# A change to a kernel

A Trainium2 kernel in raw Bass for eight cores. Each change is traced through the code before it is run; then its result is given, and at the end why.

## The inputs

From the reference program:

~~~python
D_MODEL = 1024
BATCH = 16
SEQ = 2048
DEPTH = 2
DEC_BATCH = 8
DEC_SEQ = 64
PAST_LEN = 4096
CHUNK = 64
W_A = D_MODEL
W_B = D_MODEL
W_C = D_MODEL
CONV_A = 3
CONV_B = 31
MLP_CHUNK = 128
C_GROUPS = 8
C_GROUP_DIM = W_C // C_GROUPS
N_BRANCH = 3
EPS = 1e-6
SPLITS = [W_A, W_A, W_A, W_A, 2 * W_B, W_B, W_C, W_C, W_C, D_MODEL, D_MODEL, D_MODEL]
PROJ_DIM = sum(SPLITS)
SPLIT_IDX = [int(i) for i in np.cumsum(SPLITS)[:-1]]
kernel_name = "parallel_conv_gmlp_stream_step"
def setup_inputs(seed: int = 0) -> dict:
    key = jax.random.key(seed)
    ks = jax.random.split(key, 20)
    nrm = lambda k, s: jax.random.normal(k, s, jnp.float32)
    return {
        "x_prompt": nrm(ks[0], (BATCH, SEQ, D_MODEL)),
        "x_sample": nrm(ks[1], (DEC_BATCH, DEC_SEQ, D_MODEL)),
        "cache_conv_a": nrm(ks[2], (DEPTH, DEC_BATCH, CONV_A - 1, W_A)),
        "cache_conv_b": nrm(ks[3], (DEPTH, DEC_BATCH, CONV_B - 1, W_B)),
        "norm_g": 1.0 + 0.05 * nrm(ks[4], (DEPTH, D_MODEL)),
        "w_in": nrm(ks[5], (DEPTH, D_MODEL, PROJ_DIM)) * D_MODEL ** -0.5,
        "conv_a_w": nrm(ks[6], (DEPTH, CONV_A, W_A)) * CONV_A ** -0.5,
        "conv_b_w": nrm(ks[7], (DEPTH, CONV_B, W_B)) * CONV_B ** -0.5,
        "conv_b_b": 0.02 * nrm(ks[8], (DEPTH, W_B)),
        "ln_b_g": 1.0 + 0.05 * nrm(ks[9], (DEPTH, W_B)),
        "ln_b_b": 0.02 * nrm(ks[10], (DEPTH, W_B)),
        "ln_c_g": 1.0 + 0.05 * nrm(ks[11], (DEPTH, W_C)),
        "ln_c_b": 0.02 * nrm(ks[12], (DEPTH, W_C)),
        "w_s": nrm(ks[13], (DEPTH, C_GROUPS, MLP_CHUNK, MLP_CHUNK)) * MLP_CHUNK ** -0.5,
        "b_s": 1.0 + 0.1 * nrm(ks[14], (DEPTH, C_GROUPS, MLP_CHUNK)),
        "gate_b": 0.02 * nrm(ks[15], (DEPTH, N_BRANCH, D_MODEL)),
        "w_branch": nrm(ks[16], (DEPTH, N_BRANCH, W_A, D_MODEL)) * W_A ** -0.5,
        "w_out": nrm(ks[17], (DEPTH, D_MODEL, D_MODEL)) * D_MODEL ** -0.5,
        "final_g": 1.0 + 0.05 * nrm(ks[18], (D_MODEL,)),
    }
~~~

## The kernel

This version passes the check below. Parts that the changes do not touch are left out, as marked.

~~~python
import numpy as np
from contextlib import ExitStack
import concourse.bass as bass
import concourse.mybir as mybir
from concourse.bass_utils import run_bass_kernel_spmd
F32 = mybir.dt.float32
BF16 = mybir.dt.bfloat16
AF = mybir.ActivationFunctionType
ALU = mybir.AluOpType
D = 1024
DEPTH = 2
EPS = 1e-6
KA = 3
KB = 31
HB = KB - 1
NSLOT = 4
NTMP = 10
NPROD = 4
NBLK = 34
TPREP = 1
B2AT = 6
VAT = 2
PATF = (0,)
PATL = (2, 1, 3)
CROOM = -1.0
R_CBB, R_LBG, R_LBB, R_CA, R_NG, R_FG = 0, 1, 2, 3, 6, 7
R_HALF = 8
R_GB, R_LCG, R_CB = 8, 11, 12
NROW = 12 + KB
class Sched:
    ENG = ("pe", "act", "dve", "pool", "sp")
    def __init__(self):
        self.streams = {e: [] for e in self.ENG}
        self.count = {e: 0 for e in self.ENG}
        self.known = {e: {} for e in self.ENG}
        self.last_w = {}
        self.readers = {}
        self.lane_n = {}
        self.free = {e: 0.0 for e in self.ENG}
        self.fin = {}
        self.pipe = 0.0
        self.fill = {}
        self.infill = False
        self.horizon = 0.0
        self.idle = []
    def est(self, reads, writes=()):
        t = 0.0
        for r in reads:
            w = self.last_w.get(r)
            if w is not None:
                t = max(t, self.fin[(w[0], w[1])])
        for r in writes:
            w = self.last_w.get(r)
            if w is not None:
                t = max(t, self.fin[(w[0], w[1])])
            for key, (val, src) in self.readers.get(r, {}).items():
                t = max(t, self.fin[(key, val)])
        return t
    def op(self, eng, fn, reads=(), writes=(), lane=None, cost=0.1, pipe=0.0):
        is_dma = lane is not None
        if eng in self.fill and not self.infill:
            self.infill = True
            self.horizon = self.est(reads, writes) - 0.5
            while self.horizon > self.free[eng] and self.fill[eng]():
                pass
            self.infill = False
        deps = {}
        def add(tok):
            if tok is None:
                return
            key, val, src = tok
            if src is not None and src == eng and not is_dma and eng == "pe":
                return
            if deps.get(key, 0) < val:
                deps[key] = val
        for r in reads:
            add(self.last_w.get(r))
        for w in writes:
            add(self.last_w.get(w))
            for key, (val, src) in self.readers.get(w, {}).items():
                add((key, val, src))
        if is_dma:
            n = self.lane_n.get(lane, 0)
            if n > 0:
                add((("dma", lane), 16 * n, None))
            self.lane_n[lane] = n + 1
            tok = (("dma", lane), 16 * (n + 1), None)
            inc = (("dma", lane), 16)
        else:
            self.count[eng] += 1
            tok = (eng, self.count[eng], eng)
            inc = (eng, 1)
        start = self.free[eng]
        for key, val in deps.items():
            start = max(start, self.fin[(key, val)] + 0.05)
        if eng == "pe" and start > self.free[eng] + 0.05:
            self.idle.append((start, start - self.free[eng], tuple(writes)[:1], max((self.fin[d], d) for d in deps.items())))
        self.free[eng] = start + cost
        if is_dma:
            self.pipe = max(self.pipe, start + cost) + pipe
            self.fin[(tok[0], tok[1])] = self.pipe + 2.0
        else:
            self.fin[(tok[0], tok[1])] = start + cost + (0.2 if eng == "pe" else 0.1)
        waits = []
        kn = self.known[eng]
        for key, val in deps.items():
            if kn.get(key, 0) < val:
                kn[key] = val
                waits.append((key, val))
        for r in reads:
            d = self.readers.setdefault(r, {})
            if d.get(tok[0], (0, None))[0] < tok[1]:
                d[tok[0]] = (tok[1], tok[2])
        for w in writes:
            self.last_w[w] = tok
            self.readers[w] = {}
        self.streams[eng].append((waits, fn, inc))
        return tok
    def barrier(self):
        allk = {}
        for e in self.ENG:
            if self.count[e] > 0:
                allk[e] = self.count[e]
        for lane, n in self.lane_n.items():
            allk[("dma", lane)] = 16 * n
        for e in self.ENG:
            waits = []
            kn = self.known[e]
            for key, val in allk.items():
                if key == e and e == "pe":
                    continue
                if kn.get(key, 0) < val:
                    kn[key] = val
                    waits.append((key, val))
            if waits:
                self.streams[e].append((waits, None, None))
class Free:
    def __init__(self, n):
        self.q = list(range(n))
    def get(self):
        assert self.q, "none left"
        return self.q.pop(0)
    def put(self, i):
        assert i not in self.q
        self.q.append(i)
def tile_plan(n_seq, seq_len, samp_len):
# ... lines 147 to 163 left out
def build_program(n_seq, seq_len, samp_len=64):
# ... lines 165 to 167 left out
    def din(name, shape):
        return nc.dram_tensor(name, list(shape), F32, kind="ExternalInput").ap()
    def dout(name, shape):
        return nc.dram_tensor(name, list(shape), F32, kind="ExternalOutput").ap()
# ... lines 172 to 186 left out
    wall = nc.dram_tensor("wall", [DEPTH, NBLK, 128, 4096], BF16, kind="Internal").ap()
    x1 = nc.dram_tensor("x1", [ntok * D], F32, kind="Internal").ap()
    S = Sched()
    es = ExitStack()
    with es:
        def sb(name, shape, dt):
            return es.enter_context(nc.sbuf_tensor(name, list(shape), dt))
# ... lines 194 to 199 left out
        mT = sb("mT", (128, 8, 512), BF16)
        co = sb("co", (128, 8, 512), F32)
        gluT = sb("gluT", (128, 8, HB + 512), BF16)
        xn = sb("xn", (128, 8, 512), F32)
        xr = sb("xr", (128, 4096), F32)
        pacc = sb("pacc", (128, 2, 512), F32)
        tmp_t = sb("tmp_t", (128, NTMP, 512), F32)
        prod = sb("prod", (128, NPROD, 512), F32)
        tT = sb("tT", (128, 2, KA - 1 + 512), F32)
# ... lines 209 to 222 left out
        ps = es.enter_context(nc.psum_tensor("ps", [128, 4096], F32))
        gv = xr[:, :].rearrange("p (s n) -> p s n", s=4)
        xb = xr[:, :].rearrange("p (c n) -> p c n", c=8)
        banks = Free(8)
        tmps = Free(NTMP)
        def B(b, n, rows=128):
            return ps[0:rows, b * 512:b * 512 + n]
        def PB(b):
            return (("ps", b),)
        def TM(t):
            return (("tmp", t),)
        def width(ap):
            n = 1
            for d in ap.shape[1:]:
                n *= d
            return n
        tset = [None]
        SETS = {AF.Gelu_apprx_tanh: "g", AF.Silu: "s", AF.Ln: "l", AF.Exp: "l"}
        def ACT(out, in_, func, reads, writes, **kw):
            c = 0.055 + 0.000833 * width(out)
            if "scale" in kw or "bias" in kw:
                c += 0.12
            if "accum_out" in kw:
                c += 0.2
            want = SETS.get(func)
            if func == AF.Tanh and tset[0] not in ("g", "s"):
                want = "g"
            if want is not None and want != tset[0]:
                c += 1.29
                tset[0] = want
            S.op("act", lambda e: e.activation(out=out, in_=in_, func=func, **kw), reads=reads, writes=writes, cost=c)
        def ecost(eng, out, ptr):
            if eng == "pool":
                return 0.03 + 0.00234 * width(out)
            return 0.067 + 0.00104 * width(out) + (0.06 if ptr else 0.0)
        def TT(out, in0, in1, op, reads, writes, eng="dve"):
            S.op(eng, lambda e: e.tensor_tensor(out=out, in0=in0, in1=in1, op=op), reads=reads, writes=writes,
                 cost=ecost(eng, out, False))
        def STT(out, in0, scalar, in1, op0, op1, reads, writes):
            S.op("dve", lambda e: e.scalar_tensor_tensor(out=out, in0=in0, scalar=scalar, in1=in1, op0=op0, op1=op1),
                 reads=reads, writes=writes, cost=ecost("dve", out, not isinstance(scalar, float)))
        def TS(out, in0, s1, op0, reads, writes, s2=None, op1=None, eng="dve"):
            c = ecost(eng, out, not isinstance(s1, float))
            if op1 is None:
                S.op(eng, lambda e: e.tensor_scalar(out=out, in0=in0, scalar1=s1, scalar2=None, op0=op0),
                     reads=reads, writes=writes, cost=c)
            else:
                S.op(eng, lambda e: e.tensor_scalar(out=out, in0=in0, scalar1=s1, scalar2=s2, op0=op0, op1=op1),
                     reads=reads, writes=writes, cost=c)
        def COPY(out, in_, reads, writes, eng="dve"):
            S.op(eng, lambda e: e.tensor_copy(out=out, in_=in_), reads=reads, writes=writes, cost=0.15)
        def DMA(out, in_, reads, writes, lane, eng="sp", pipe=0.75):
            if eng != "sp":
                lane = eng + "_" + lane
            S.op(eng, lambda e: e.dma_start(out=out, in_=in_), reads=reads, writes=writes, lane=lane, cost=0.6, pipe=pipe)
        def PE(fn, reads, writes, cost, more=False):
            if not more:
                for w in writes:
                    lw = S.last_w.get(w)
                    assert not (lw is not None and lw[2] == "pe" and not S.readers.get(w)), ("PSUM overwrite", w)
            S.op("pe", fn, reads=reads, writes=writes, cost=cost)
        def pcol(l, c, r):
            return par[:, l, c, r:r + 1]
        now = [0]
        dues = []
        dseq = [0]
        chains = []
        def later(n, fn):
            dseq[0] += 1
            dues.append((now[0] + n, dseq[0], fn))
        def run_due():
            while True:
                ready = [d for d in dues if d[0] <= now[0]]
                if not ready:
                    return
                ready.sort(key=lambda d: (d[0], d[1]))
                for d in ready:
                    dues.remove(d)
                for d in ready:
                    d[2]()
        class Chain:
            def __init__(self, gen, name):
                self.gen = gen
                self.name = name
                self.cond = None
                self.done = False
                self.step()
                chains.append(self)
            def step(self):
                try:
                    self.cond = next(self.gen)
                except StopIteration:
                    self.done = True
            def ready(self):
                c = self.cond
                if callable(c):
                    return c()
                eng, reads, writes = c
                e = S.est(reads, writes)
                T = S.free["pe"]
                if eng == "pe":
                    return e + 3.0 <= T
                return e <= max(T, S.free[eng]) and S.free[eng] <= T + 1.0
            def finish(self):
                while not self.done:
                    if callable(self.cond) and not self.cond():
                        ok = False
                        for ch in list(chains):
                            if ch is not self and not ch.done and (not callable(ch.cond) or ch.cond()):
                                ch.step()
                                ok = True
                                break
                        assert ok, self.name
                        continue
                    self.step()
                if self in chains:
                    chains.remove(self)
        def advance():
            for ch in list(chains):
                n = 0
                while n < 4 and not ch.done and ch.ready():
                    ch.step()
                    n += 1
                if ch.done:
                    chains.remove(ch)
        def fillers():
            S.infill = True
            S.horizon = S.free["pe"]
            for e in ("act", "dve", "pool"):
                while S.free[e] < S.free["pe"] - 0.3 and S.fill[e]():
                    pass
            S.infill = False
        def tick():
            now[0] += 1
            run_due()
            ring_pump()
            store_pump()
            advance()
            fillers()
        def flush():
            while dues:
                now[0] += 1
                run_due()
# ... lines 366 to 369 left out
        W_PHASE = {"B1": 0, "V": 4, "M": 6, "UZ": 18, "O": 22, "A": 24, "B2": 32}
        def blk_id(key):
            return W_PHASE[key[0]] + key[1]
        raw = set()
        def emit_load(n):
            idx, l, key = plan[n]
            b = blk_id(key)
            s = n % NSLOT
            if ("wall", l, b) not in S.last_w:
                raw.add(n)
                gate = (("xn", 1),) if n < NSLOT else ()
                DMA(wring[:, s, :], wblk[l, b], gate, (("w", s),), "w%d" % s, eng="pool", pipe=7.2)
            else:
                DMA(wring[:, s, :], wall[l, b], (("wall", l, b), ("wh", l, b)), (("w", s),), "w%d" % s, pipe=3.03)
        def ring_pump():
            while ring["next"] < len(plan) and ring["next"] < ring["use"] + NSLOT and ring["next"] - NSLOT not in live:
                n = ring["next"]
                if ("wall", plan[n][1], blk_id(plan[n][2])) not in S.last_w and n >= NSLOT:
                    if S.est((), (("w", n % NSLOT),)) + 2.0 > S.free["pe"]:
                        return
                emit_load(ring["next"])
                ring["next"] += 1
        def store(n):
            l, b = plan[n][1], blk_id(plan[n][2])
            if n in raw and ("wall", l, b) not in S.last_w and use_no[n] >= store_no[b]:
                DMA(wall[l, b], wring[:, n % NSLOT, :], (("w", n % NSLOT),), (("wall", l, b),), "ws%d" % (n % NSLOT),
                    pipe=3.03)
        def store_pump():
            for n in range(max(ring["use"], NSLOT), ring["next"]):
                if S.est((("w", n % NSLOT),)) <= S.free["pe"]:
                    store(n)
# ... lines 401 to 414 left out
        def wdone(idx, key):
            live.discard(slot_of[(idx, key)])
            ring_pump()
        def wtile(s, t, kk):
            return wring[:, s, (t * 8 + kk) * 128:(t * 8 + kk + 1) * 128]
        def proj(s, t, b, NT, rhs, reads):
            def f(e):
                ins = None
                for kk in range(8):
                    ins = e.matmul(B(b, NT), lhsT=wtile(s, t, kk), rhs=rhs(kk), start=(kk == 0), stop=(kk == 7))
                return ins
            PE(f, tuple(reads) + (("w", s),), PB(b), 8 * NT * 0.000422)
        def H(it):
            return it["n"] % 2
        def hread(it):
            return tuple(("hT", H(it), c) for c in range(8))
        def hproj(it, s, t, b, fine=False):
            h = H(it)
            NT = it["NT"]
            if fine:
                for kk in range(8):
                    def f(e, kk=kk):
                        return e.matmul(B(b, NT), lhsT=wtile(s, t, kk), rhs=hT[:, h, kk, 0:NT], start=(kk == 0),
                                        stop=(kk == 7))
                    PE(f, (("hT", h, kk), ("w", s)), PB(b), NT * 0.000422, more=(kk > 0))
                return
            proj(s, t, b, NT, lambda kk: hT[:, h, kk, 0:NT], hread(it))
        def xview(ap, it):
            c0, NT = it["col"], it["NT"]
            return ap[c0 * D:(c0 + NT) * D].rearrange("(p c n) -> p c n", p=128, c=8)
        def bsum_mm(k, NT, b):
            def f(e):
                e.matmul(B(b, NT), lhsT=ones[:, :], rhs=hl[:, k, 0, 0:NT], start=True, stop=False)
                return e.matmul(B(b, NT), lhsT=ones[:, :], rhs=hl[:, k, 1, 0:NT], start=False, stop=True)
            PE(f, (("hl", k, 0), ("hl", k, 1), "ones"), PB(b), 2 * NT * 0.000422)
        lock = [False]
        def free_lock():
            return not lock[0]
        def hi_lo(src, res, NT, k, eng):
            yield ("act", res, (("hl", k, 0),))
            ACT(hl[:, k, 0, 0:NT], src, AF.Copy, res, (("hl", k, 0),))
            yield (eng, (("hl", k, 0),), (("hl", k, 1),))
            TT(hl[:, k, 1, 0:NT], src, hl[:, k, 0, 0:NT], ALU.subtract, res + (("hl", k, 0),), (("hl", k, 1),), eng=eng)
        def rms_stats(it, xt, xname, eng, ok=None):
            NT = it["NT"]
            if ok is not None:
                yield lambda: ok(0)
            acc = tmps.get()
            for c in range(8):
                if ok is not None:
                    yield lambda c=c: ok(c)
                yield ("act", ((xname, c),), ())
                if c == 0:
                    ACT(tmp_t[:, acc, 0:NT], xt[:, c, 0:NT], AF.Square, ((xname, c),), TM(acc))
                else:
                    t = tmps.get()
                    ACT(tmp_t[:, t, 0:NT], xt[:, c, 0:NT], AF.Square, ((xname, c),), TM(t))
                    yield (eng, TM(t), ())
                    TT(tmp_t[:, acc, 0:NT], tmp_t[:, acc, 0:NT], tmp_t[:, t, 0:NT], ALU.add, TM(acc) + TM(t), TM(acc),
                       eng=eng)
                    tmps.put(t)
            yield ("act", TM(acc), ())
            yield free_lock
            lock[0] = True
            for y in hi_lo(tmp_t[:, acc, 0:NT], TM(acc), NT, 0, eng):
                yield y
            tmps.put(acc)
            yield ("pe", (("hl", 0, 1),), ())
            yield lambda: len(banks.q) >= 3
# ... lines 484 to 490 left out
        def load_x(dst, dname, src, res, it, ok=None, aft=None):
            v = xview(src, it)
            NT = it["NT"]
            for c in range(8):
                rd = () if res is None else ((res, it["t"], c),)
                if aft is not None:
                    rd += (aft,)
                if ok is not None:
                    yield lambda c=c: ok(c)
                yield ("sp", rd, ((dname, c),))
                DMA(dst[:, c, 0:NT], v[:, c, :], rd, ((dname, c),), "%sl%d" % (dname, c))
        def norm(it, eng, ok, okm, okl=None, src=None, aft=None):
            l, NT, h = it["l"], it["NT"], H(it)
# ... lines 504 to 511 left out
            for c in range(8):
                yield ("dve", ((xname, c),) + PB(b), (("hT", h, c),))
                STT(hT[:, h, c, 0:NT], xt[:, c, 0:NT], pcol(l, c, R_NG), B(b, NT), ALU.mult, ALU.mult,
                    ((xname, c), "par") + PB(b), (("hT", h, c),))
            banks.put(b)
        def resid(it, ok):
            yield ok
            for y in load_x(xb, "xr", xin if it["l"] == 0 else x1, None if it["l"] == 0 else "x1", it):
                yield y
        def final(it, eng):
            l, NT = it["l"], it["NT"]
            if l < DEPTH - 1:
                v = xview(x1, it)
                for c in range(8):
                    yield lambda c=c: it["o_n"] > c
                    yield ("sp", (("xr", c),), ())
                    DMA(v[:, c, :], xb[:, c, 0:NT], (("xr", c),), (("x1", it["t"], c),), "xs%d" % c)
                return
            for y in rms_stats(it, xb, "xr", eng, lambda c: it["o_n"] > c):
# ... lines 531 to 533 left out
            for c in range(8):
                yield ("dve", PB(b), ())
                STT(xb[:, c, 0:NT], xb[:, c, 0:NT], pcol(l, c, R_FG), B(b, NT), ALU.mult, ALU.mult,
                    (("xr", c), "par") + PB(b), (("xr", c),))
                yield ("sp", (("xr", c),), ())
                DMA(v[:, c, :], xb[:, c, 0:NT], (("xr", c),), (("yo", it["t"], c),), "xs%d" % c)
            banks.put(b)
        def conv_w(it):
            return sum(n for _, n, _ in it["segs"]) + HB * (len(it["segs"]) - 1)
        def glu_in(j, k, W):
            return gluT[:, j, k:k + W]
        def lnb(it):
            l, W = it["l"], it["cw"]
            e = "pool"
            prev = None
            for n in range(8):
                yield lambda n=n: len(it["fin"]) > n
                j = it["fin"][n]
                yield ("act", (("co", j),), ())
                t = tmps.get()
                ACT(tmp_t[:, t, 0:W], co[:, j, 0:W], AF.Square, (("co", j),), TM(t))
                if n == 0:
                    prev = (j, t)
                    continue
                yield (e, TM(t), ())
                if n == 1:
                    yield lambda: "vch" in it and it["vch"].done
                    yield (e, TM(t), ())
                    j0, t0 = prev
                    TT(acc_s[:, 0, 0:W], co[:, j0, 0:W], co[:, j, 0:W], ALU.add, (("co", j0), ("co", j)), (("acc", 0),), eng=e)
                    TT(acc_s[:, 1, 0:W], tmp_t[:, t0, 0:W], tmp_t[:, t, 0:W], ALU.add, TM(t0) + TM(t), (("acc", 1),), eng=e)
                    tmps.put(t0)
                else:
                    TT(acc_s[:, 0, 0:W], acc_s[:, 0, 0:W], co[:, j, 0:W], ALU.add, (("acc", 0), ("co", j)), (("acc", 0),), eng=e)
                    TT(acc_s[:, 1, 0:W], acc_s[:, 1, 0:W], tmp_t[:, t, 0:W], ALU.add, (("acc", 1),) + TM(t), (("acc", 1),), eng=e)
                tmps.put(t)
            yield ("act", (("acc", 1),), ())
            yield free_lock
            lock[0] = True
            for k in range(2):
                for y in hi_lo(acc_s[:, k, 0:W], (("acc", k),), W, k, "dve"):
                    yield y
            yield ("pe", (("hl", 0, 1), ("hl", 1, 1)), ())
            yield lambda: len(banks.q) >= 4
            bm = banks.get()
            bsum_mm(0, W, bm)
            bq = banks.get()
            bsum_mm(1, W, bq)
            lock[0] = False
            yield ("act", PB(bm), ())
            t = tmps.get()
            ACT(tmp_t[:, t, 0:W], B(bm, W), AF.Square, PB(bm), TM(t))
            yield ("dve", TM(t) + PB(bq), ())
            STT(B(bq, W), B(bq, W), EPS, tmp_t[:, t, 0:W], ALU.add, ALU.subtract, PB(bq) + TM(t), PB(bq))
            tmps.put(t)
            TS(B(bq, W), B(bq, W), EPS, ALU.max, PB(bq), PB(bq))
            yield ("act", PB(bq), ())
            ACT(B(bq, W), B(bq, W), AF.Ln, PB(bq), PB(bq))
            ACT(B(bq, W), B(bq, W), AF.Exp, PB(bq), PB(bq), scale=-0.5)
            for j in range(8):
                yield ("dve", (("co", j),) + PB(bm), ())
                TT(co[:, j, 0:W], co[:, j, 0:W], B(bm, W), ALU.subtract, (("co", j),) + PB(bm), (("co", j),))
                yield ("dve", (("co", j),) + PB(bq), ())
                TT(co[:, j, 0:W], co[:, j, 0:W], B(bq, W), ALU.mult, (("co", j),) + PB(bq), (("co", j),))
            banks.put(bm)
            banks.put(bq)
            for j in range(8):
                yield ("act", (("co", j),), ())
                ACT(co[:, j, 0:W], co[:, j, 0:W], AF.Silu, (("co", j), "par"), (("co", j),), scale=pcol(l, j, R_LBG),
                    bias=pcol(l, j, R_LBB))
        dq = []
        def gate(it, j):
            return j in it["co_ok"]
        def dve_chain(it, chs):
            l, W = it["l"], it["cw"]
            bk = [banks.get() for _ in chs]
            for ci, (j, ks) in enumerate(chs):
                k = ks[0]
                kw = dict(bias=pcol(l, j, R_CBB)) if k == 0 else {}
                ACT(B(bk[ci], W), glu_in(j, k, W), AF.Identity if k == 0 else AF.Copy, (("glu", j), "par"), PB(bk[ci]),
                    scale=pcol(l, j, R_CB + k), **kw)
            n = max(len(c[1]) for c in chs)
            for i in range(1, n):
                for ci, (j, ks) in enumerate(chs):
                    if i >= len(ks):
                        continue
                    k, b = ks[i], bk[ci]
                    rd = (("glu", j), "par")
                    if i == len(ks) - 1:
                        yield (j, PB(b))
                        STT(co[:, j, 0:W], glu_in(j, k, W), pcol(l, j, R_CB + k), B(b, W), ALU.mult, ALU.add,
                            rd + PB(b), (("co", j),))
                    else:
                        yield (PB(b),)
                        STT(B(b, W), glu_in(j, k, W), pcol(l, j, R_CB + k), B(b, W), ALU.mult, ALU.add,
                            rd + PB(b), PB(b))
            for b in bk:
                banks.put(b)
            for j, ks in chs:
                it["fin"].append(j)
        def dve_rest(it):
            l, W = it["l"], it["cw"]
            sh = it["sh"]
            bk = {}
            def more(j):
                return sh[j]["hi"] >= max(sh[j]["lo"], 1)
            while more(6) or more(7):
                for j in (7, 6):
                    if not more(j):
                        continue
                    yield (PB(bk[j]) if j in bk else (),)
                    if not more(j):
                        continue
# ... lines 647 to 649 left out
                    if j not in bk:
                        b = bk[j] = banks.get()
                        sh[j]["two"] = True
                        ACT(B(b, W), glu_in(j, k, W), AF.Copy, rd, PB(b), scale=pcol(l, j, R_CB + k))
                    else:
                        b = bk[j]
                        STT(B(b, W), glu_in(j, k, W), pcol(l, j, R_CB + k), B(b, W), ALU.mult, ALU.add,
                            rd + PB(b), PB(b))
            for j in (7, 6):
                if j in bk:
                    yield (j, "part", (("pacc", j - 6),))
                    TT(co[:, j, 0:W], pacc[:, j - 6, 0:W], B(bk[j], W), ALU.add, (("pacc", j - 6),) + PB(bk[j]),
                       (("co", j),))
                    banks.put(bk[j])
                    it["fin"].append(j)
        forced = [False]
        def fill_dve():
# ... lines 667 to 690 left out
        def pool_job(it, js):
            sh = {j: dict(lo=0, hi=KB - 1, two=False) for j in js}
            if 7 in js:
                it["sh"] = sh
            pq.append(dict(it=it, js=js, sh=sh, turn=0, adds=[]))
        def pool_over(job):
            return not job["adds"] and all(c["lo"] > c["hi"] for c in job["sh"].values())
        def pool_part(it, j):
            c = it["sh"][j]
            if c["lo"] <= c["hi"]:
                return False
            return not any(job["it"] is it and a[0] == j for job in pq for a in job["adds"])
        def late(eng, reads, writes):
            return not forced[0] and S.est(reads, writes) > max(S.free[eng], S.horizon)
        def fill_act():
            while pq and pool_over(pq[0]):
# ... lines 707 to 733 left out
            kw = dict(bias=pcol(l, j, R_CBB)) if k == 0 else {}
            ACT(out, glu_in(j, k, W), AF.Identity if k == 0 else AF.Copy, (("glu", j), "par"), res,
                scale=pcol(l, j, R_CB + k), **kw)
            c["lo"] += 1
            job["turn"] ^= 1
            return True
        def fill_pool():
# ... lines 741 to 746 left out
            W = it["cw"]
# ... lines 748 to 755 left out
            acc, ares = pacc[:, ci, 0:W], (("pacc", ci),)
            out, ores = (co[:, j, 0:W], (("co", j),)) if full else (acc, ares)
            TT(out, acc, prod[:, p, 0:W], ALU.add, ares + (("prod", p),), ores, eng="pool")
            if full:
                it["fin"].append(j)
            return True
        S.fill["dve"] = fill_dve
# ... lines 763 to 768 left out
            def left():
                return any(job["it"] is it for job in dq) or any(job["it"] is it and not pool_over(job) for job in pq)
# ... lines 771 to 779 left out
        def halo_b(it, prev):
# ... lines 781 to 788 left out
            for (t0, n, kind) in it["segs"]:
                if kind == "s":
                    TS(gluT[:, :, off:off + HB], chal_f[:, l], 2.0, ALU.mult, ("chal",) + allg, allg, eng="pool")
                off += HB + n
        def seg_offs(it, h):
            out = []
            off = 0
            for (t0, n, kind) in it["segs"]:
                out.append((t0, n, kind, off))
                off += h + n
            return out
        def b1_init(it, prev):
            it["cw"] = conv_w(it)
            it["fin"] = []
            it["m_done"] = False
            it["co_ok"] = set(range(8)) if prev is None else set()
        def b1_jobs(it, j):
            if j == 1:
                dq.append(dict(it=it, chs=[(0, list(range(KB))), (1, list(range(KB)))]))
            elif j == 3:
                pool_job(it, (2, 3))
            elif j == 5:
                dq.append(dict(it=it, chs=[(4, list(range(KB))), (5, list(range(KB)))]))
            elif j == 7:
                pool_job(it, (6, 7))
                dq.append(dict(it=it, chs=None))
                it["lnb"] = Chain(lnb(it), "lnb%d" % it["n"])
        def b1_block(it, q, s, done, aside=False):
            NT = it["NT"]
            for j in (2 * q, 2 * q + 1):
# ... lines 819 to 822 left out
                hproj(it, s, (j % 2) * 2 + 1, b2)
                if j % 2 == 1 and done is not None:
                    wdone(*done)
                t = tmps.get()
                ACT(tmp_t[:, t, 0:NT], B(b2, NT), AF.Tanh, PB(b2), TM(t), scale=0.5)
                banks.put(b2)
                def ev(j=j, b1=b1, t=t):
                    for (t0, n, kind, off) in seg_offs(it, HB):
                        dst = yb[:, j, t0:t0 + n] if aside else gluT[:, j, off + HB:off + HB + n]
                        STT(dst, tmp_t[:, t, t0:t0 + n], 1.0,
                            ps[:, b1 * 512 + t0:b1 * 512 + t0 + n], ALU.add, ALU.mult, TM(t) + PB(b1),
                            (("yb" if aside else "glu", j),))
                        if it["end"]:
                            gi = 0 if kind == "p" else 1
                            e0 = t0 + n - HB
                            STT(gfin[:, gi, j, :], tmp_t[:, t, e0:e0 + HB], 1.0,
                                ps[:, b1 * 512 + e0:b1 * 512 + e0 + HB], ALU.add, ALU.mult, TM(t) + PB(b1),
                                (("gfin", gi),))
                    tmps.put(t)
                    banks.put(b1)
                    if not aside:
# ... lines 844 to 846 left out
        def b1_swap(it, prev):
            yield lambda: not any(job["it"] is prev for job in dq) and \
                all(job["it"] is not prev or pool_over(job) for job in pq)
            halo_b(it, prev)
            NT = it["NT"]
            for j in range(8):
                yield ("sp", (("yb", j),), (("glu", j),))
                DMA(gluT[:, j, HB:HB + NT], yb[:, j, 0:NT], (("yb", j),), (("glu", j),), "sw%d" % j, pipe=0.5)
                b1_jobs(it, j)
        def ya_swap(it):
            NT = it["NT"]
            for j in range(8):
                yield ("sp", (("m", j),), (("ya", j),))
                DMA(ya[:, j, 0:NT], mT[:, j, 0:NT], (("m", j),), (("ya", j),), "sy%d" % j, pipe=0.5)
        def ph_B1(it, prev):
            l, idx = it["l"], it["n"]
# ... lines 863 to 868 left out
            if it["end"]:
                def fin():
                    for gi, dst in ((0, nbp[l, it["q"]]), (1, nbs[l])):
                        if gi == 0 or len(it["segs"]) > 1:
                            g = gfin[:, gi].rearrange("p a b -> p (a b)")
                            TS(g, g, 0.5, ALU.mult, (("gfin", gi),), (("gfin", gi),), eng="pool")
                            DMA(dst, g, (("gfin", gi),), (("nb", l, it["q"], gi),), "ob%d" % gi)
                later(3, fin)
        def ph_B1two(it, it2, cn):
            halo_b(it, None)
# ... lines 879 to 882 left out
            for who, q in tuple((w, q) for w in range(2) for q in range(4)):
                if who:
                    cn.finish()
                    store(q)
                else:
# ... lines 888 to 890 left out
        def ph_V(it):
# ... lines 892 to 899 left out
            SR = tuple(("st", q) for q in range(6))
# ... lines 901 to 903 left out
                    def f(e, b=b, hf=hf, c0=c0, rows=rows):
                        ins = None
                        for kk in range(8):
                            ins = e.matmul(B(b, 512, rows), lhsT=hT[:, h, kk, c0:c0 + rows],
                                           rhs=wring[:, sV[hf], kk * 512:(kk + 1) * 512], start=(kk == 0), stop=(kk == 7))
                        return ins
# ... lines 910 to 916 left out
            def c4(q):
                return st[:, q:q + 4]
            def apply(s, c0, rows, kind):
# ... lines 920 to 922 left out
                if kind == "s":
                    ac = acc_s[:, :, :].rearrange("p a n -> p (a n)")
                    ar = (("acc", 0), ("acc", 1))
                    ACT(gv[0:rows, s, :], gv[0:rows, s, :], AF.Identity, g + (SR[4], SR[5]), g, scale=sc, bias=bi)
                    yield lambda: it["pv"] is None or it["pv"]["lnb"].done
                    yield ("sp", (), ar)
                    DMA(ac[0:rows, :], lcg_in[l].partition_broadcast(rows), (), ar, "gb")
                    yield ("dve", ar + g, ())
                    TT(gv[0:rows, s, :], gv[0:rows, s, :], ac[0:rows, :], ALU.mult, g + ar, g)
                    yield ("sp", (), ar)
                    DMA(ac[0:rows, :], lcb_in[l].partition_broadcast(rows), (), ar, "gb")
                    yield ("dve", ar + g, ())
                    TT(gv[0:rows, s, :], gv[0:rows, s, :], ac[0:rows, :], ALU.add, g + ar, g)
                    yield ("sp", g, ())
                    DMA(nvs[l], gv[0:rows, s, :], g, (("nvs", l),), "ov")
            def stats():
                for s, (c0, rows, kind) in enumerate(chunks):
# ... lines 940 to 943 left out
                yield ("pool", (SR[0], SR[1], SR[2]), ())
                TT(c4(S0), c4(S0), c4(S1), ALU.add, (SR[0], SR[1]), (SR[0],), eng="pool")
                TS(c4(S0), c4(S0), -1.0 / D, ALU.mult, (SR[0],), (SR[0],), eng="pool")
                TT(c4(MM), c4(S0), c4(S0), ALU.mult, (SR[0],), (SR[3],), eng="pool")
                TT(c4(MM), c4(E2), c4(MM), ALU.subtract, (SR[3], SR[2]), (SR[3],), eng="pool")
                TS(c4(MM), c4(MM), 0.0, ALU.max, (SR[3],), (SR[3],), s2=EPS, op1=ALU.add, eng="pool")
                TT(c4(RR), c4(MM), mhalf[:, :], ALU.pow, (SR[3], "mhalf"), (SR[4],), eng="pool")
                TT(c4(NM), c4(S0), c4(RR), ALU.mult, (SR[0], SR[4]), (SR[5],), eng="pool")
                for s, (c0, rows, kind) in enumerate(chunks):
                    yield ("act", (SR[5],), ())
                    for y in apply(s, c0, rows, kind):
                        yield y
            def start():
                it["vch"] = Chain(stats(), "v%d" % idx)
            later(1, start)
        def m_gate(it, ss, tt, j, k):
            NT = it["NT"]
            b = banks.get()
            hproj(it, ss, tt, b)
            t = tmps.get()
            ACT(tmp_t[:, t, 0:NT], B(b, NT), AF.Tanh, PB(b) + ("par",), TM(t), scale=0.5, bias=pcol(it["l"], j, R_GB + k))
            banks.put(b)
            return t
        def m_branch(it, ss, tt, k, t, nxt):
            NT = it["NT"]
            yk, nm = ((ya, "ya"), (yb, "yb"), (yc, "yc"))[k]
            b = banks.get()
            proj(ss, tt, b, NT, lambda kk: yk[:, kk, 0:NT], tuple((nm, c) for c in range(8)))
            def ev():
                STT(tmp_t[:, t, 0:NT], tmp_t[:, t, 0:NT], 1.0, B(b, NT), ALU.add, ALU.mult, TM(t) + PB(b), TM(t))
                banks.put(b)
                nxt()
            later(1, ev)
        def ph_Mac(it, pr, half, keep):
# ... lines 978 to 986 left out
            def add():
                TT(keep[j][0], tmp_t[:, t0, 0:NT], tmp_t[:, t2, 0:NT], ALU.add, TM(t0) + TM(t2), keep[j][1], eng="pool")
                tmps.put(t2)
                if keep[j][2] is None:
                    tmps.put(t0)
            if keep[j] is None:
                keep[j] = (tmp_t[:, t0, 0:NT], TM(t0), t0)
            m_branch(it, s, 3, 2, t2, add)
            wdone(idx, ("M", 3 * pr + half))
            yield
        def ph_Mb(it, pr, keep, eng):
            idx, NT = it["n"], it["NT"]
            s = wload(idx, ("M", 3 * pr + 2))
            for half in range(2):
# ... lines 1001 to 1003 left out
                def add(j=j, t1=t1):
                    it["mb_n"] = j + 1
                    ap, res, t0 = keep[j]
                    TT(mT[:, j, 0:NT], ap, tmp_t[:, t1, 0:NT], ALU.add, res + TM(t1), (("m", j),), eng=eng)
                    tmps.put(t1)
                    if t0 is not None:
                        tmps.put(t0)
                m_branch(it, s, 2 * half + 1, 1, t1, add)
                if half == 1:
                    wdone(idx, ("M", 3 * pr + 2))
                yield
        def ph_M(it):
            keep = [None] * 8
            for pr in range(4):
                for half in range(2):
                    for y in ph_Mac(it, pr, half, keep):
                        yield
                for y in ph_Mb(it, pr, keep, "pool"):
                    yield
        def ph_O(it, half):
            idx, NT = it["n"], it["NT"]
            s = wload(idx, ("O", half))
            for t in range(4):
# ... lines 1027 to 1031 left out
                def ev(b=b, d=d):
                    STT(xb[:, d, 0:NT], B(b, NT), 0.5, xb[:, d, 0:NT], ALU.mult, ALU.add, PB(b) + (("xr", d),), (("xr", d),))
                    banks.put(b)
                    it["o_n"] = d + 1
                later(1, ev)
                yield
        def sm(it, j, tu):
            l, NT = it["l"], it["NT"]
            bs = banks.get()
            def f(e):
                ins = None
                n = len(it["chunks"])
                for s, (c0, rows, kind) in enumerate(it["chunks"]):
                    ins = e.matmul(ps[:, bs * 512 + c0:bs * 512 + c0 + rows], lhsT=v_t[0:rows, s, j * 128:(j + 1) * 128],
                                   rhs=wsT[0:rows, l, j, 0:rows], start=(s == 0), stop=(s == n - 1),
                                   skip_group_check=True)
                return ins
            PE(f, tuple(("v", s) for s in range(len(it["chunks"]))) + (("wsT", l),), PB(bs), 0.23)
            def ev1():
                nf = NT // 128
                bv = ps[:, bs * 512:bs * 512 + nf * 128].rearrange("p (s n) -> p s n", n=128)
                STT(bv, bv, pcol(l, j, R_LCG), bias_sm[:, l, j, :].unsqueeze(1).to_broadcast([128, nf, 128]), ALU.mult,
                    ALU.add, PB(bs) + ("par", ("bsm", l)), PB(bs))
                r = NT - nf * 128
                if r:
                    bw = ps[:, bs * 512 + nf * 128:bs * 512 + NT]
                    STT(bw, bw, pcol(l, j, R_LCG), bias_sm[:, l, j, 0:r], ALU.mult, ALU.add,
                        PB(bs) + ("par", ("bsm", l)), PB(bs))
            def ev2():
                TT(yc[:, j, 0:NT], B(bs, NT), tmp_t[:, tu, 0:NT], ALU.mult, PB(bs) + TM(tu), (("yc", j),))
                banks.put(bs)
                tmps.put(tu)
            later(1, ev1)
            later(2, ev2)
        def ph_UZ(it, q, pend):
            idx, NT = it["n"], it["NT"]
            s = wload(idx, ("UZ", q))
            for jj in range(2):
                j = 2 * q + jj
                bu = banks.get()
                hproj(it, s, jj * 2, bu)
                tu = tmps.get()
                ACT(tmp_t[:, tu, 0:NT], B(bu, NT), AF.Gelu_apprx_tanh, PB(bu), TM(tu))
                banks.put(bu)
                yield
                bz = banks.get()
                hproj(it, s, jj * 2 + 1, bz)
                if jj == 1:
                    wdone(idx, ("UZ", q))
                tt = tmps.get()
                ACT(tmp_t[:, tt, 0:NT], B(bz, NT), AF.Tanh, PB(bz), TM(tt), scale=0.5)
                def ev1(bz=bz, tt=tt):
                    STT(B(bz, NT), tmp_t[:, tt, 0:NT], 1.0, B(bz, NT), ALU.add, ALU.mult, PB(bz) + TM(tt), PB(bz))
                    tmps.put(tt)
                def ev2(bz=bz, tu=tu):
                    TT(tmp_t[:, tu, 0:NT], B(bz, NT), tmp_t[:, tu, 0:NT], ALU.mult, PB(bz) + TM(tu), TM(tu))
                    banks.put(bz)
                later(1, ev1)
# ... lines 1090 to 1094 left out
        def ph_A(*its):
# ... lines 1096 to 1103 left out
            if it["end"]:
                def fin():
                    DMA(nap[l, it["q"]], hal_a[:, :, :].rearrange("p a b -> p (a b)"), tuple(("hal_a", j) for j in range(8)),
                        (("na", l, it["q"], 0),), "oa0")
                    if len(it["segs"]) > 1:
                        DMA(nas[l], hal_s[:, :, :].rearrange("p a b -> p (a b)"), tuple(("hal_s", j) for j in range(8)),
                            (("na", l, 0, 1),), "oa1")
                later(3, fin)
        def a_tile(it, j, s, r3, done, aside):
                l, NT = it["l"], it["NT"]
                offs = seg_offs(it, KA - 1)
                AW = NT + (KA - 1) * (len(offs) - 1)
                yt, yname = (mT, "m") if aside else (ya, "ya")
                TR = (("tT", r3),)
                bc = banks.get()
                hproj(it, s, 0, bc)
                t1 = tmps.get()
                ACT(tmp_t[:, t1, 0:NT], B(bc, NT), AF.Copy, PB(bc), TM(t1))
                banks.put(bc)
                for (t0, n, kind, off) in offs:
# ... lines 1124 to 1133 left out
                def e_t(bx=bx, t1=t1, r3=r3, TR=TR, j=j):
                    for (t0, n, kind, off) in offs:
                        TT(tT[:, r3, off + KA - 1:off + KA - 1 + n], ps[:, bx * 512 + t0:bx * 512 + t0 + n],
                           tmp_t[:, t1, t0:t0 + n], ALU.mult, PB(bx) + TM(t1), TR)
                    tmps.put(t1)
                    for (t0, n, kind, off) in offs:
                        if kind == "s":
                            COPY(hal_s[:, j, :], tT[:, r3, off + n:off + n + KA - 1], TR, (("hal_s", j),), eng="pool")
                        else:
                            COPY(hal_a[:, j, :], tT[:, r3, off + n:off + n + KA - 1], TR, (("hal_a", j),), eng="pool")
                def e_k(k, bx=bx, r3=r3, TR=TR, j=j):
                    if k == 0:
                        ACT(B(bx, AW), tT[:, r3, 0:AW], AF.Copy, TR + ("par",), PB(bx), scale=pcol(l, j, R_CA))
                    else:
                        STT(B(bx, AW), tT[:, r3, k:k + AW], pcol(l, j, R_CA + k), B(bx, AW), ALU.mult, ALU.add,
                            TR + ("par",) + PB(bx), PB(bx))
                later(1, e_t)
# ... lines 1151 to 1158 left out
                hproj(it, s, 3, bz)
                if done is not None:
                    wdone(*done)
                t2 = tmps.get()
                ACT(tmp_t[:, t2, 0:NT], B(bz, NT), AF.Silu, PB(bz), TM(t2))
                banks.put(bz)
                def e_3(bb=bb, t2=t2):
                    TT(tmp_t[:, t2, 0:NT], B(bb, NT), tmp_t[:, t2, 0:NT], ALU.mult, PB(bb) + TM(t2), TM(t2))
                    banks.put(bb)
                def e_y(bx=bx, t2=t2, j=j):
                    for (t0, n, kind, off) in offs:
                        TT(yt[:, j, t0:t0 + n], ps[:, bx * 512 + off:bx * 512 + off + n], tmp_t[:, t2, t0:t0 + n],
                           ALU.mult, PB(bx) + TM(t2), ((yname, j),))
                    banks.put(bx)
                    tmps.put(t2)
                later(1, e_3)
                later(3, e_y)
                yield
        def ph_B2(it, nxt):
# ... lines 1178 to 1180 left out
            for j in range(8):
# ... lines 1182 to 1188 left out
                def e_y(j=j, bz=bz):
                    for (t0, n, kind, off) in offs:
                        TT(yb[:, j, t0:t0 + n], co[:, j, off:off + n], ps[:, bz * 512 + t0:bz * 512 + t0 + n], ALU.mult,
                           PB(bz) + (("co", j),), (("yb", j),))
                    banks.put(bz)
                    if nxt is not None:
                        nxt["co_ok"].add(j)
# ... lines 1196 to 1223 left out
                def f(e, b=b, hf=hf):
                    ins = None
                    for gg in range(4):
                        g = hf * 4 + gg
                        ins = e.matmul(ps[:, b * 512 + gg * 128:b * 512 + (gg + 1) * 128],
                                       lhsT=lb[:, g * 128:(g + 1) * 128], rhs=wl[:, g * 128:(g + 1) * 128],
                                       start=True, stop=True)
                    return ins
# ... lines 1232 to 1243 left out
        def addp(i, *keys):
            for k in keys:
                plan.append((i["n"], i["l"], k))
        for n, it in enumerate(items):
# ... lines 1248 to 1301 left out
        def drive(gen):
            for _ in gen:
                tick()
# ... lines 1305 to 1322 left out
        for n, it in enumerate(items):
# ... lines 1324 to 1335 left out
            def vres(pv=pv, cr=cr, it=it):
                cr.append(Chain(resid(pv, lambda: it["vch"].done), "res%d" % pv["n"]))
# ... lines 1338 to 1416 left out
        it = items[-1]
        cr = Chain(resid(it, lambda: True), "res")
        NT = it["NT"]
# ... lines 1420 to 1438 left out
        for i, k in enumerate(keys):
            sems[k] = es.enter_context(nc.semaphore("sem%d" % i))
        block = es.enter_context(nc.Block())
        def emit(eng_handle, name):
            for waits, fn, inc in S.streams[name]:
                for key, val in waits:
                    eng_handle.wait_ge(sems[key], val)
                if fn is None:
                    continue
                ins = fn(eng_handle)
                ins.then_inc(sems[inc[0]], inc[1])
        @block.tensor
        def _(e):
            emit(e, "pe")
        @block.scalar
        def _(e):
            emit(e, "act")
        @block.vector
        def _(e):
            emit(e, "dve")
        @block.gpsimd
        def _(e):
            emit(e, "pool")
        @block.sync
        def _(e):
            emit(e, "sp")
    return nc
N_CORES = 8
def weight_blocks(w_in, w_branch, w_out):
    def tl(w, c0):
        return w[:, c0:c0 + 128].reshape(8, 128, 128).transpose(1, 0, 2).reshape(128, 1024)
# ... lines 1470 to 1502 left out
    def chan(a):
        return a.reshape(DEPTH, -1, 8, 128).transpose(3, 0, 2, 1)
# ... lines 1505 to 1525 left out
def kernel(**inputs):
# ... lines 1527 to 1533 left out
    R = res.results
# ... lines 1535 to 1545 left out
    def rows_of(a, n):
        return np.asarray(a).reshape(a.shape[:-2] + (128, 8, n)).swapaxes(-1, -3).reshape(a.shape[:-2] + (n, D))
# ... lines 1548 to 1555 left out
~~~

## The check

Each version is built for the chip and then run in the instruction-level simulator with its race detector on. The run must end, and the outputs must be finite and agree with the reference within bounds. A version can fail by a data race, a semaphore race, a deadlock, NaN or inf, wrong values, a read of memory that it has not written, or a refusal by the build. The simulator fills memory that was never written with NaN and refuses most reads of bytes that still belong to an earlier tile. The race detector takes semaphore waits and drains, with what follows from them, as order. Queue order serves between TensorE's matmuls and transposes, except in the row-tile case below; on another engine it does not order a compute instruction's write after an earlier compute instruction's read, whatever the distance. It also counts as data races, when nothing orders them, two engines on one PSUM bank and 32-partition quadrant, reads included; two matmuls from different row tiles of one tiling mode into one bank and quadrant; and two Pool instructions in which different Q7 cores both read or both write the same 16 partitions, the cores being counted from each operand's start partition. A wait on an engine's compute instruction covers its earlier compute instructions. Most reads of SBUF or PSUM bytes last written under another tensor's name are refused, padding included.

## Change 1, to the kernel above

~~~diff
--- before.py
+++ after.py
@@ -56,7 +56,7 @@
             for key, (val, src) in self.readers.get(r, {}).items():
                 t = max(t, self.fin[(key, val)])
         return t
-    def op(self, eng, fn, reads=(), writes=(), lane=None, cost=0.1, pipe=0.0):
+    def op(self, eng, fn, reads=(), writes=(), lane=None, cost=0.1, pipe=0.0, lat=2.0):
         is_dma = lane is not None
         if eng in self.fill and not self.infill:
             self.infill = True
@@ -98,7 +98,7 @@
         self.free[eng] = start + cost
         if is_dma:
             self.pipe = max(self.pipe, start + cost) + pipe
-            self.fin[(tok[0], tok[1])] = self.pipe + 2.0
+            self.fin[(tok[0], tok[1])] = self.pipe + lat
         else:
             self.fin[(tok[0], tok[1])] = start + cost + (0.2 if eng == "pe" else 0.1)
         waits = []
@@ -271,10 +271,10 @@
                      reads=reads, writes=writes, cost=c)
         def COPY(out, in_, reads, writes, eng="dve"):
             S.op(eng, lambda e: e.tensor_copy(out=out, in_=in_), reads=reads, writes=writes, cost=0.15)
-        def DMA(out, in_, reads, writes, lane, eng="sp", pipe=0.75):
+        def DMA(out, in_, reads, writes, lane, eng="sp", pipe=0.75, lat=2.0):
             if eng != "sp":
                 lane = eng + "_" + lane
-            S.op(eng, lambda e: e.dma_start(out=out, in_=in_), reads=reads, writes=writes, lane=lane, cost=0.6, pipe=pipe)
+            S.op(eng, lambda e: e.dma_start(out=out, in_=in_), reads=reads, writes=writes, lane=lane, cost=0.6, pipe=pipe, lat=lat)
         def PE(fn, reads, writes, cost, more=False):
             if not more:
                 for w in writes:
@@ -590,7 +590,18 @@
             yield ("act", PB(bq), ())
             ACT(B(bq, W), B(bq, W), AF.Ln, PB(bq), PB(bq))
             ACT(B(bq, W), B(bq, W), AF.Exp, PB(bq), PB(bq), scale=-0.5)
-            for j in range(8):
+            tm, tq = tmps.get(), tmps.get()
+            ACT(tmp_t[:, tm, 0:W], B(bm, W), AF.Copy, PB(bm), TM(tm))
+            ACT(tmp_t[:, tq, 0:W], B(bq, W), AF.Copy, PB(bq), TM(tq))
+            def share():
+                for j in range(6, 8):
+                    yield (e, (("co", j),) + TM(tm), ())
+                    TT(co[:, j, 0:W], co[:, j, 0:W], tmp_t[:, tm, 0:W], ALU.subtract, (("co", j),) + TM(tm), (("co", j),), eng=e)
+                    TT(co[:, j, 0:W], co[:, j, 0:W], tmp_t[:, tq, 0:W], ALU.mult, (("co", j),) + TM(tq), (("co", j),), eng=e)
+                tmps.put(tm)
+                tmps.put(tq)
+            sub = Chain(share(), "lnp%d" % it["n"])
+            for j in range(6):
                 yield ("dve", (("co", j),) + PB(bm), ())
                 TT(co[:, j, 0:W], co[:, j, 0:W], B(bm, W), ALU.subtract, (("co", j),) + PB(bm), (("co", j),))
                 yield ("dve", (("co", j),) + PB(bq), ())
@@ -598,6 +609,8 @@
             banks.put(bm)
             banks.put(bq)
             for j in range(8):
+                if j == 6 and not sub.done:
+                    sub.finish()
                 yield ("act", (("co", j),), ())
                 ACT(co[:, j, 0:W], co[:, j, 0:W], AF.Silu, (("co", j), "par"), (("co", j),), scale=pcol(l, j, R_LBG),
                     bias=pcol(l, j, R_LBB))
~~~

### Trace

1. The diff, hunk by hunk.
- `Sched.op` gains `lat=2.0`; `self.fin[...] = self.pipe + lat` replaces `+ 2.0`. Touches the cost model only.
- `DMA` gains `lat=2.0` and passes it to `S.op`.
- `lnb`: two slots `tm, tq` from `tmps`; two ScalarE copies from PSUM banks `bm`, `bq` into `tmp_t`; a new chain `share` does subtract and multiply on `co[:, 6]` and `co[:, 7]` on `e = "pool"`, then returns both slots; the VectorE loop shrinks to `range(6)`.
- `lnb` Silu loop: `sub.finish()` at `j == 6` if the chain is not done.

2. `lat`. No call passes it, so every DMA still gets `self.pipe + 2.0`. Waits come from `deps`, which do not read `lat`. These hunks change nothing emitted.

3. Are the new operands legal? The Trainium skill, page "PSUM — Partial Sum Buffer", states that GpSimd has no PSUM access and that ScalarE may read it. The Pool operands are `co[:, j, 0:W]` and `tmp_t[:, tm/tq, 0:W]`, both from `sb(...)`, F32, 128 partitions from partition 0. The copies read `B(bm, W)`, 128 rows by W fp32, inside one bank since `B(b, n)` starts at `b * 512` and `co` has 512 columns. `AF.Copy` carries no bias. Pool subtract and mult have the same form as the Pool `TT` calls in `lnb` and `stats`; all operands start in the same partition, so each Q7 core handles its own 16 partitions in both instructions. No new tensor is allocated.

4. Who writes `tm` and `tq` before the first read? `ACT(tmp_t[:, tm, 0:W], B(bm, W), ...)` declares `TM(tm)` as written, columns 0:W. Pool reads the same columns with `TM(tm)` in its reads, so `add(self.last_w.get(r))` makes Pool wait on the act semaphore at that count. The multiply lists `TM(tq)` likewise. Earlier users of the slot: `op` adds the last writer and all `readers` of `("tmp", t)` for a write, so the copy waits for them. The `tq` copy follows `Exp` on ScalarE; the skip in `add` applies to `eng == "pe"` alone, so ScalarE waits on its own semaphore for `Exp`. Closed by that line.

5. PSUM banks: do two engines meet on `bm` or `bq`? The same PSUM page warns that two engines on one bank and quadrant collide even when both only read. `op` orders read after write and write after read, never read after read. New reads: ScalarE on `bm`, then on `bq`. Take act counts Ln = a, Exp = a+1, copy of `bm` = a+2, copy of `bq` = a+3.
- VectorE j = 0 subtract reads `("co", 0)` and `PB(bm)`. The last writer of `PB(bm)` is `bsum_mm(0, W, bm)` on PE. The last writer of `("co", 0)` is the VectorE `STT` ending `dve_chain`; its readers are the act `Square` and the Pool add, all emitted before the statistics. No dependency reaches a+2.
- VectorE j = 0 multiply reads `PB(bq)`, last writer `Exp`, so it waits for a+1 only. The copy at a+3 reads the same bank with no wait either way.

6. How did the old code order `bm`? Its one ScalarE read, `Square` of `B(bm, W)` into `t`, was waited on by the VectorE `STT(... PB(bq) + TM(t) ...)`, which precedes the loop on that queue. The new copies have no such link to VectorE: their outputs go to Pool only. In the other direction, copy a+2 waits for PE and for the slot's earlier users, all emitted before the VectorE loop; it cannot cover the later subtracts.

7. Can an interleaved VectorE instruction close the gap? `yield ("dve", (("co", j),) + PB(bm), ())` suspends the chain before j = 0. `ready` compares `S.est` of those keys, all long finished, with `max(T, S.free[eng])`, and needs `S.free["dve"] <= T + 1.0`. The act copies play no part in that test. If ready, `advance` steps up to 4 times in the same call, so the j = 0 subtract and multiply follow directly; only `fill_dve` can come between. A VectorE instruction emitted in the gap that waits on an act count of a+3 or more would cover both copies, for instance the `STT` after a `Tanh` in an `ev`. `fill_dve` and the driver loop are left out, so which instructions fall between is not shown. Such cover would be needed at every item and every layer; the printed lines give it for none. In time the accesses are adjacent too: the multiply starts right after `Exp`, while ScalarE runs two copies of about 0.055 + 0.000833 × 512 = 0.48 each, and the VectorE loop alternates between `bm` and `bq`, all four quadrants.

8. Bank release. `banks.put(bm)` and `banks.put(bq)` come after j = 5. The next PE write waits on `readers` of `("ps", b)`, which hold act a+2 or a+3 and the last VectorE read. The `PSUM overwrite` assert sees readers for `bm`, and an act last writer for `bq`. Sound.

9. The chain `share`. The constructor steps to the j = 6 yield and appends to `chains`. Step two emits j = 6 subtract and multiply, step three j = 7 and both `tmps.put`. The multiply waits on the Pool semaphore for the subtract through `("co", j)`. The subtract waits for the earlier readers of `co[:, j]`. Slots return only after their last read is emitted. All conditions are tuples, so `finish` steps straight through and removes the chain; `advance` took `list(chains)` before `sub` existed or removes it itself when done, in which case `not sub.done` skips `finish`. One case remains: `lnb` runs after `sub`? It stands earlier in the list, so `finish` can remove `sub` while the copied list still holds it; `advance` then finds `ch.done` and calls `chains.remove(ch)` a second time, which raises at build. This needs `share` still pending when the Silu loop reaches j = 6, at least 18 steps (5 ticks) later, with Pool lagging past `T + 1.0`. Possible, not shown.

10. Silu order. `finish` runs before the j = 6 yield, so Silu on 6 and 7 waits for the Pool multiply. Values equal the old ones, as the copies are fp32.

11. Slot count. Two of `NTMP = 10` are held longer; `ph_Mac` keeps slots too. `assert self.q` could fire, but the peak depends on lines left out.

12. Weighing. Two build errors (steps 9 and 11) are possible only under unseen schedules. The unordered ScalarE and VectorE reads of `bm` and `bq` follow from printed lines and recur for every item. The forecast is a PSUM bank conflict reported as a data race at the first `lnb` without accidental cover.

Verdict before the run: it fails with a data race (chance of passing: 9 in 100).

### Result

The version failed with a data race.

~~~text
PsumBankConflict: PSUM bank conflict (core 0): Activation READ(ps) and the earlier DVE READ(ps) both use PSUM bank 0, partitions 0-31, and nothing orders them: the earlier instruction is DVE instruction #335 and engine Activation is only synchronized with DVE instructions through #334.
Prior Instruction I-34429 : DVE TensorTensor out=[dt.float32@co_set:[[4096, 128], [1, 512]]] in=[dt.float32@co_set:[[4096, 128], [1, 512]], dt.float32@ps_set:[[4096, 128], [1, 512]]] op=AluOpType.subtract  update:S[sem2]++1
Current Instruction I-24354 : ACT Activation out=[dt.float32@tmp_t_set+2048:[[5120, 128], [1, 512]]] in=[dt.float32@ps_set:[[4096, 128], [1, 512]], 0, 1, 0] func=ActivationFunctionType.Copy  update:S[sem1]++1
~~~

## Trying a fix

Step 5 found it: DVE #335 is the `co[:, 0]` subtract reading `bm`, here PSUM bank 0, and the Activation is the `tm` copy; both are readers, so neither waits. Declaring each copy a writer of its bank makes the loop wait, for `bq` too.

~~~diff
--- before.py
+++ after.py
@@ -592,6 +592,6 @@
             ACT(B(bq, W), B(bq, W), AF.Exp, PB(bq), PB(bq), scale=-0.5)
             tm, tq = tmps.get(), tmps.get()
-            ACT(tmp_t[:, tm, 0:W], B(bm, W), AF.Copy, PB(bm), TM(tm))
-            ACT(tmp_t[:, tq, 0:W], B(bq, W), AF.Copy, PB(bq), TM(tq))
+            ACT(tmp_t[:, tm, 0:W], B(bm, W), AF.Copy, PB(bm), TM(tm) + PB(bm))
+            ACT(tmp_t[:, tq, 0:W], B(bq, W), AF.Copy, PB(bq), TM(tq) + PB(bq))
             def share():
                 for j in range(6, 8):
~~~

The copies become the last writers of `bm` and `bq`, so the first VectorE subtract and multiply wait for them, and a later owner of the bank waits for both engines. Every new wait is on an instruction emitted earlier, so no cycle arises. The failing version built, but the changed estimates may shift the chains enough to exhaust `tmps` or trigger the double `chains.remove`. A second hidden race is possible, though the share's SBUF accesses all carry keys. Chance of passing: 85 in 100.

The patched version passed the check.

The pass confirms that the two changed lines remove the reported conflict and bring up no other at these schedules; the patched version was not run on a chip. It cures the fault: real waits now separate the accesses. It gives up the overlap of each copy with VectorE's first use of that bank, and keeps the Pool share. The `bq` line was not tested alone. Adding `TM(tm)` and `TM(tq)` to the VectorE reads was another place to mend.

## Why change 1 failed

The rule comes from the Trainium skill, page "PSUM — Partial Sum Buffer": two engines on one bank and quadrant collide even when both read. `Sched.op` orders a read after `last_w` and a write after `readers`, never a read after a read. Before the change, the ScalarE `Square` of `bm` was covered by the VectorE `STT` that reads `TM(t)` ahead of the loop. By that page a chip would raise `PSUM_COLLISION` and could read wrong data when the accesses overlap (not run).

The trace in hindsight. The forecast of the trace was right. Step 5 decided it. The run stopped at the `bm` pair and did not reach the `bq` pair, and the repair covers both.

In step 7 "follow directly" holds only if at least two of the four steps of that `advance` call remain after the step that creates `sub`; otherwise other chains or the driver can emit VectorE instructions in between.

In step 9 "at least 18 steps" is right, but "5 ticks" is not the least. Twelve loop yields and six Silu yields precede `sub.finish()`, so it runs in step 19 counting the creating one; at 4 per `advance` that can be 4 ticks later.

Steps 7 and 11 leaned on left-out lines (`fill_dve`, the driver, the slot peak). The results settle them for these schedules: nothing covered the copy, and both versions built. The patched version keeps the possible double `chains.remove` and the two extra slots; neither stopped the build.

To carry over. When a change adds a reader on a second engine to a PSUM bank, check whether the dependency tracker orders read against read; where it does not, find the wait that separates the new reader from each reader on another engine that uses the same quadrants of that bank.
